# A change to a kernel

A Trainium2 kernel in raw Bass. Each change is traced through the code before it is run; then its result is given, and at the end why.

## The inputs

From the reference program:

~~~python
D_MODEL = 1024
BATCH = 1
SEQ = 512
DEPTH = 1
CHUNK = 64
Q_BLOCK = 128
N_MEM = 256
MIX_WIDTH = D_MODEL
FOX_WIDTH = MIX_WIDTH // 2
HGRN_WIDTH = MIX_WIDTH - FOX_WIDTH
FOX_HEAD_DIM = 64
FOX_HEADS = FOX_WIDTH // FOX_HEAD_DIM
HGRN_KEY_DIM = 128
HGRN_HEADS = HGRN_WIDTH // HGRN_KEY_DIM
HGRN_VAL_DIM = HGRN_WIDTH // HGRN_HEADS
X_HEADS = 4
X_HEAD_DIM = D_MODEL // X_HEADS
D_FF = 4 * D_MODEL
EPS = 1e-6
SPLITS = (FOX_WIDTH, FOX_WIDTH, FOX_WIDTH, FOX_HEADS, HGRN_WIDTH, HGRN_WIDTH, HGRN_WIDTH, HGRN_WIDTH)
IN_COLS = sum(SPLITS)
DEPTH_2 = 2
GRID_W = 64
POOL_WINDOWS = (2, 4, 8, 16)
N_POOL_GROUPS = 4
POOL_GROUP_DIM = D_MODEL // 8
POOL_DIM = N_POOL_GROUPS * POOL_GROUP_DIM
ATT_HEADS = 8
ATT_KV_HEADS = 2
ATT_HEAD_DIM = D_MODEL // 16
ATT_Q_DIM = ATT_HEADS * ATT_HEAD_DIM
ATT_KV_DIM = ATT_KV_HEADS * ATT_HEAD_DIM
ROPE_THETA = 10000.0
EVEN_IN_DIM = POOL_DIM + ATT_Q_DIM + 2 * ATT_KV_DIM
EVEN_MIX_DIM = POOL_DIM + ATT_Q_DIM
MLSTM_HEADS = 8
CONV_K = 5
def setup_inputs(seed=0):
    out = dict(first_inputs(seed))
    for name, value in second_inputs(seed + 1).items():
        if name != "x":
            out[name + "_2"] = value
    return out
def setup_inputs(seed=0):
    import zlib
    import numpy as np
    out = dict(_drawn_inputs(seed))
    spreads = {}
    factors = {'norm_mix_g': 3.332,
     'hgrn_lb_logits': 8.0,
     'hgrn_norm_g': 6.187,
     'norm_x_g': 8.0,
     'norm_mem_g': 8.0,
     'norm_ff_g': 2.985,
     'ev_b_pool_2': 6.106,
     'ev_q_gain_2': 8.0,
     'ev_k_gain_2': 8.0,
     'od_conv_b_2': 25.502}
    for name, (base, spread) in spreads.items():
        noise = np.random.default_rng([zlib.crc32(name.encode()), seed]).standard_normal(out[name].shape)
        drawn = base * np.exp(spread * noise) if base else spread * noise
        out[name] = __import__('jax').numpy.asarray(drawn.astype(out[name].dtype))
    for name, factor in factors.items():
        out[name] = (out[name] * factor).astype(out[name].dtype)
    return out
~~~

## The kernel

This version passes the check below. Parts that the changes do not touch are left out, as marked.

~~~python
from contextlib import ExitStack
import numpy as np
import concourse.bass as bass
from concourse import mybir
F32 = mybir.dt.float32
F32R = mybir.dt.float32r
BF16 = mybir.dt.bfloat16
U32 = mybir.dt.uint32
ALU = mybir.AluOpType
ACT = mybir.ActivationFunctionType
AX = mybir.AxisListType.X
P = 128
D = 1024
S = 512
KC = D // P
TB = S // P
M_MEM = 256
EPS = 1e-6
UC = 256
# ... lines 20 to 26 left out
ML_H, ML_V = 8, 128
WINDOWS = (2, 4, 8, 16)
CONV_K = 5
# ... lines 30 to 38 stand in the diff
        units.append((w, k0, kc, c0, cols, blocks))
    at = {}
    def stage(name):
        at[name] = (len(units), sum(u[5] for u in units))
    stage("in")
    for c0 in (0, 256, 512, 768):
        add("w_in", 0, KC, c0, UC)
    add("w_in", 0, KC, 1536, P, 1)
    for c0 in (1024, 1280, 2056, 2312, 1544, 1800, 3080, 3336, 2568, 2824):
        add("w_in", 0, KC, c0, UC)
    stage("out")
    for c0 in range(0, D, UC):
        add("w_out", 0, KC, c0, UC)
    stage("xkv")
    for c0 in range(0, 2 * D, UC):
        add("w_xkv", 0, KC, c0, UC)
    stage("xq")
    for c0 in range(0, D, UC):
        add("w_xq", 0, KC, c0, UC)
    stage("xo")
    for c0 in range(0, D, UC):
        add("w_xo", 0, KC, c0, UC)
    stage("ff1")
    for g in range(FF1 // D):
        for c0 in range(g * D, (g + 1) * D, UC):
            add("w1", 0, KC, c0, UC)
        for c0 in range(0, D, UC):
            add("w2", g * KC, KC, c0, UC)
    stage("ev_in")
    for c0 in (1024, 512, 768, 0, 256):
        add("ev_w_in_2", 0, KC, c0, UC)
    stage("ev_out")
    for c0 in range(0, D, UC):
        add("ev_w_out_2", 0, KC, c0, UC)
    for layer in range(2):
# ... lines 74 to 92 left out
UNITS, AT = plan()
# ... lines 94 to 105 left out
CROSS_BANK = (3, 0)
CROSS_SCORES = (4, 5, 1, 2)
# ... lines 108 to 129 left out
NORMS = {n: i for i, n in enumerate(("mix", "x", "ff1", "ev", "ff2_0", "od", "ff2_1"))}
SQ0 = {n: 8 * (i - 1) + (8 if i > NORMS["ev"] else 0) for n, i in NORMS.items() if i}
ADD0 = {n: q // 8 * 7 for n, q in SQ0.items()}
PR_RING = 4
# ... lines 134 to 139 stand in the diff
X_ORDER = (4, 0, 1, 2, 3, 6, 7, 5)
SUM_BANK = (4, 5, 6, 4, 5)
ROPE_BANK = (7, 6, 7, 4, 5)
# ... lines 143 to 145 left out
def ranges(name):
    starts = sorted(v[0] for v in AT.values())
    n = AT[name][0]
    return n, starts[starts.index(n) + 1]
# ... lines 150 to 158 left out
def bass_block_pair(nc, a, out):
    BASE = 16512
    top = [0]
    def place(name, shape, dt, offset=None):
        size = int(np.prod(shape[1:])) * (2 if dt == BF16 else 4)
        if offset is None:
            offset = top[0]
            top[0] += -(-size // 32) * 32
        return nc.alloc_sbuf_tensor_at(name, shape, dt, offset=BASE + offset), offset
# ... lines 168 to 173 left out
    uH, UHOFF = place("uH", [P, KC, S], F32R)
    uL, ULOFF = place("uL", [P, KC, S], F32R)
    cst = place("cst", [P, N_CONST, P], F32)[0]
# ... lines 177 to 183 stand in the diff
    T, TOFF = [], []
    for i in range(2):
        t, o = place(f"T{i}", [P, S], F32)
# ... lines 187 to 200 left out
    AR = top[0]
    assert BASE + AR + 57600 <= 229344, AR
    ident = cst[:, C_IDENT, :]
    ones = cst[:, C_ONES, :]
    eps = small[:, 0:1]
    nmax = small[:, 4:8]
    rsum = small[:, 8:12]
    rinv = small[:, 12:16]
# ... lines 209 to 215 stand in the diff
    mden = small[:, 64:72]
    hstat = small[:, 72:104]
    hrs = small[:, 104:136]
    nmraw = small[:, 136:140]
    warm = small[:, 140:141]
    root = small[:, 168:172]
    rootinv = small[:, 150:154]
    msq = small[:, 154:158]
    nt1 = small[:, 172:176]
    nt2 = small[:, 176:180]
    root2 = small[:, 180:184]
    nt3 = small[:, 184:188]
    fconst = small[:, 188:190]
    hnt = adab[:, 0:64]
    gm = small[:, 160:168]
    xtok = place("xtok", [P, TB, D], F32, AR)[0]
    vrow = place("vrow", [P, P], F32, AR + 16384)[0]
    brow = place("brow", [P, P], F32, AR + 16896)[0]
# ... lines 234 to 276 left out
    adaw = [place(f"adaw{i}", [P, KC, UC], F32, AR + 8192 * i)[0] for i in range(ADA_RING)]
    wacc = place("wacc", [P, UC], F32, AR + 44032)[0]
    adacc = [place(f"adacc{i}", [P, UC], F32, AR + 8192 * ADA_RING + 1024 * i)[0] for i in range(2)]
# ... lines 280 to 329 left out
    with ExitStack() as ctx:
        ps = [ctx.enter_context(nc.psum_tensor(f"ps{i}", [P, S], F32)) for i in range(8)]
# ... lines 332 to 340 left out
        cst_in, csts_in, x_in, vec_in, vec_tr, vec_cols = sem("cst_in"), sem("csts_in"), [sem(f"x_in{i}") for i in range(TB)], sem("vec_in"), sem("vec_tr"), sem("vec_cols")
        x_tr, x_cols, x_last = sem("x_tr"), sem("x_cols"), sem("x_last")
        setup, setup_d = sem("setup"), sem("setup_d")
# ... lines 344 to 359 left out
        ada_in = [sem(f"ada_in{i}") for i in range(ADA_RING)]
        ada_step = sem("ada_step")
        ada_acc, ada_mm, mod_done = sem("ada_acc"), sem("ada_mm"), sem("mod_done")
# ... lines 363 to 390 left out
        def _(sp):
# ... lines 392 to 406 left out
            def gates_everywhere(h):
                if h >= 2:
                    sp.wait_ge(mx_done, TB * (h - 1))
                sp.dma_start(fbc[h % 2][:], frows[h:h + 1, :].to_broadcast([P, S])).then_inc(f_bc[h % 2], 16)
# ... lines 411 to 427 left out
                sp.dma_start(mtok[:, mb, :], a["mem"][0, mb * P:(mb + 1) * P, :]).then_inc(mem_in, 16)
            loads(AT["out"][0] + 4, AT["ff1"][0])
# ... lines 430 to 438 stand in the diff
            load_ada(0, 0, 0)
            load_ada(0, 0, 1)
# ... lines 441 to 444 left out
            with sp.Fori(1, 3) as i:
                for u in range(8):
                    if u < 4:
                        load(n0 + u, i * 8 + (n0 + u), w1v[:, :, bass.ds(i * D + u * UC, UC)])
                    else:
                        load(n0 + u, i * 8 + (n0 + u), w2v[:, bass.ds(i * KC, KC), (u - 4) * UC:(u - 3) * UC])
# ... lines 451 to 458 left out
            sp.dma_start(icnt[:], a["icount"].rearrange("(o g) t -> o g t", o=1).to_broadcast([P, 4, S])).then_inc(ev_in, 16)
# ... lines 460 to 480 left out
            sp.dma_start(hgain[:], a["od_head_gain_2"].rearrange("o h v -> o (h v)").to_broadcast([P, D])).then_inc(gain_in, 16)
# ... lines 482 to 486 left out
            for s in range(2 * ML_H):
# ... lines 488 to 491 left out
                sp.dma_start(bcr[s % BC_RING][:], mrows[row:row + 1, :].to_broadcast([P, S])).then_inc(bc_in[s % BC_RING], 16)
# ... lines 493 to 501 left out
        def _(pool):
# ... lines 503 to 544 left out
            for half in range(2):
                nc.gpsimd.memset(gvp[:, half, :, 0:64].bitcast(F32), 0.0)
                nc.gpsimd.memset(gvp[:, half, :, 128:192].bitcast(F32), 0.0)
                nc.gpsimd.memset(gvp[:, half, :, 256:320].bitcast(F32), 0.0).then_inc(g_pad, 1)
# ... lines 549 to 569 left out
            for grp, w in enumerate(WINDOWS):
# ... lines 571 to 573 left out
                src, half = pu[:, grp, :], 1
                for lev in range(grp + 1):
# ... lines 576 to 578 left out
                    dst = pw[lev % 2]
                    nc.gpsimd.tensor_tensor(dst[:, 0:n_out], src[:, 0:n_out], src[:, half:half + n_out], ALU.add).then_inc(gstep, 1)
                    g += 1
                    src, half = dst[:], 2 * half
# ... lines 583 to 634 left out
        def _(act):
            acts = [0]
            def chain(ins):
                acts[0] += 1
                ins.then_inc(astep, 1)
                act.wait_ge(astep, acts[0])
# ... lines 641 to 660 left out
            def highs_and_squares(n, name, b, first=0, gain=None, raw=None):
                def raw_highs(js):
                    if raw is not None:
                        q0, dst, scale = raw
                        for j in js:
                            nc.scalar.activation(dst[:, j, :], xT[:, j, :], ACT.Identity, scale=scale(j)).then_inc(op_hi, 1)
# ... lines 667 to 680 left out
            def roots(name):
                act.wait_ge(sum_done, NORMS[name])
                act.wait_ge(inv_done, NORMS[name])
                nc.scalar.activation(root, ps[6][:, 0:4], ACT.Sqrt, bias=eps, scale=1.0 / D).then_inc(root_done, 1)
# ... lines 685 to 699 left out
            def attention(kind, beside={}):
# ... lines 701 to 704 left out
                for s in range(ns + 7 + late):
# ... lines 706 to 725 left out
                    for o in outputs(kind, s - 5 - late):
                        act.wait_ge(pv_done, c["pv0"] + (o + 1 if kind == "cross" else 2 * o + 2))
                        nc.scalar.activation(uH[:, c["col0"] + o, :], ps[OUT_BANK[kind] + o % 2][:], ACT.Copy).then_inc(op_hi, 1)
            def cross_attention():
# ... lines 730 to 732 left out
                for s in range(ns + 8):
# ... lines 734 to 751 left out
                    if s >= 9 and s % 2 == 1:
                        o = (s - 9) // 2
                        act.wait_ge(pv_done, pv0 + o + 1)
                        nc.scalar.activation(uH[:, o, :], ps[CROSS_BANK[o % 2]][:], ACT.Copy).then_inc(op_hi, 1)
            def grid_attention(beside):
                step0 = ATT["grid"]["step0"]
                ns = GA_H * TB
                for s in range(ns + 10):
# ... lines 760 to 783 left out
                    if s >= 16 and s % 8 == 0:
                        o = s // 8 - 2
                        act.wait_ge(g_out, o + 1)
                        nc.scalar.activation(uH[:, 4 + o, :], gout[:], ACT.Copy).then_inc(op_hi, 1)
# ... lines 788 to 790 left out
            def fox_attention():
                ns = FOX_H * TB
                for s in range(ns + 7):
# ... lines 794 to 816 left out
                    if s == 27:
                        act.wait_ge(blk_taken, TAKEN[FOX_FILL[0] + 12])
                        nc.scalar.activation(gq[:], gq[:], ACT.Silu).then_inc(h_act, 1)
                        nc.scalar.activation(gg[:], gg[:], ACT.Silu).then_inc(h_act, 1)
# ... lines 821 to 826 left out
                    for o in outputs("fox", s - 5):
                        act.wait_ge(pv_done, 2 * o + 2)
                        nc.scalar.activation(uH[:, o, :], ps[o % 2][:], ACT.Copy).then_inc(op_hi, 1)
# ... lines 830 to 851 left out
            def first_decays(x):
                if x == 0:
                    decays_high(0)
# ... lines 855 to 861 stand in the diff
                src = a[name]
                nd = len(src.shape)
                flat = {1: "a -> a", 2: "a b -> (a b)", 3: "a b c -> (a b c)"}[nd]
                src = src if nd == 1 else src.rearrange(flat)
                act.dma_start(vrow[r0:r0 + count, :], src.rearrange("(r m) -> r m", m=P)).then_inc(vec_in, 16)
            for name, r0 in (("ev_q_gain_2", V_QG), ("ev_k_gain_2", V_KG)):
# ... lines 868 to 873 stand in the diff
            nc.scalar.activation(warm, eps, ACT.Sqrt)
            for tb in range(TB):
                act.wait_ge(x_in[tb], 16)
                chain(nc.scalar.activation(xdump[:], xtok[:, tb, :], ACT.Square, accum_out=msq[:, tb:tb + 1]))
            nc.scalar.activation(root, msq, ACT.Sqrt, bias=eps, scale=1.0 / D).then_inc(root_done, 1)
            high(0)
            for x in (6, 7):
                act.wait_ge(x_tr, x + 1)
                nc.scalar.activation(xT[:, X_ORDER[x], :], ps[X_ORDER[x]][:], ACT.Copy).then_inc(x_last, 1)
# ... lines 883 to 889 stand in the diff
                o, scale = x % 4, FOX_D ** -0.5 if x < 4 else 1.0
                act.wait_ge(blk_done, x + 1)
                nc.scalar.activation((qe, ke)[x // 4][o][0:64, :], ps[x % 4][0:64, :], ACT.Copy, scale=scale)
                nc.scalar.activation((qd, kdd)[x // 4][o][64:128, :], ps[x % 4][64:128, :], ACT.Copy, scale=scale).then_inc(f_hi, 1)
            for u in range(FOX_UNIT):
# ... lines 895 to 900 left out
                if u == 5:
# ... lines 902 to 904 left out
                    nc.scalar.activation(frow[1][:], frow[1][:], ACT.Ln, bias=ones[0:FOX_H, 0:1]).then_inc(f_l, 1)
# ... lines 906 to 941 left out
            nc.scalar.activation(mstat[:, 4:6], mstat[:, 0:2], ACT.Sqrt, bias=eps, scale=1.0 / D).then_inc(m_root, 1)
# ... lines 943 to 1041 left out
            def pool_high(j):
# ... lines 1043 to 1046 left out
                nc.scalar.activation(T[j % 2][:], ps[3 * (j % 2)][:], ACT.Identity, bias=cols[:, V_BPOOL + j:V_BPOOL + j + 1],
                                     scale=cols[:, V_SPOOL + j:V_SPOOL + j + 1]).then_inc(op_t, 1)
# ... lines 1049 to 1051 left out
            def gated_ffn(layer):
# ... lines 1053 to 1056 left out
                def pair(p, i=None):
# ... lines 1058 to 1060 left out
                    for c in range(2):
                        act.wait_ge(blk_done, add(None if i is None else i * 24, b + c + 1))
                        act.wait_ge(blk_taken, add(taken, TAKEN[b] - 1 + c))
                        nc.scalar.activation(R[c][:], ps[(b + c) % 4][:], ACT.Silu).then_inc(silu_done, 1)
# ... lines 1065 to 1070 left out
                for c in range(2):
                    act.wait_ge(r_scaled, 2 * layer + c + 1)
                    nc.scalar.activation(R[c][:], R[c][:], ACT.Silu, bias=fconst[:, c:c + 1]).then_inc(silu_done, 1)
# ... lines 1074 to 1103 left out
            def conv_silus(js):
                for j in js:
                    act.wait_ge(c_y, j + 1)
                    nc.scalar.activation(cy[:, j, :], cy[:, j, :], ACT.Silu).then_inc(c_silu, 1)
# ... lines 1108 to 1121 left out
            nc.scalar.activation(Frow[:], Frow[:], ACT.Ln, bias=ones[0:64, 0:1]).then_inc(r_ln, 1)
# ... lines 1123 to 1183 left out
        def _(dve):
            steps = [0]
            def chain(ins):
                steps[0] += 1
                ins.then_inc(dstep, 1)
                dve.wait_ge(dstep, steps[0])
            def norm_add(name, j, twice=False):
                for g in range(2 if twice else 1):
                    q = SQ0[name] + (2 * j + g if twice else j)
                    acc = (ssum, gsum)[g]
# ... lines 1194 to 1196 left out
                    if j == 0:
                        nc.vector.tensor_copy(acc[:], sq[q % 2][:]).then_inc(sq_added, 1)
                    else:
                        dve.wait_ge(sq_added, ADD0[name] + q - SQ0[name])
                        nc.vector.tensor_tensor(acc[:], acc[:], sq[q % 2][:], ALU.add).then_inc(sq_added, 1)
# ... lines 1202 to 1331 left out
            def grid_attention(beside):
                step0 = ATT["grid"]["step0"]
                ns = GA_H * TB
                for s in range(ns + 10):
# ... lines 1336 to 1366 left out
                    if s >= 17 and s % 8 == 1:
                        o = s // 8 - 2
                        low_op(Q0["ev_mix"] + MIX_OUT[o], uL[:, 4 + o, :], gout[:], uH[:, 4 + o, :])
            def fox_attention(beside):
                ns = FOX_H * TB
                for s in range(ns + 8):
# ... lines 1373 to 1387 left out
                    for o in outputs("fox", s - 6):
                        low_op(Q0["mix"] + o, uL[:, o, :], ps[o % 2][:], uH[:, o, :])
            nc.vector.memset(eps, EPS).then_inc(setup_d, 1)
            for x, j in enumerate(X_ORDER[:KC - 2]):
                dve.wait_ge(x_tr, x + 1)
                nc.vector.tensor_copy(xT[:, j, :], ps[j][:]).then_inc(x_cols, 1)
# ... lines 1394 to 1400 stand in the diff
            for x, _ in enumerate(normed_steps("mix", col(V_MIX), Q0["mix_norm"])):
                if x == 1:
                    dve.wait_ge(x_last, 2)
            dve.wait_ge(csts_in, 16)
            nc.vector.tensor_copy(identb[:], ident).then_inc(setup_d, 1)
            nc.vector.tensor_copy(causalb[:], cst[:, C_CAUSAL, :]).then_inc(setup_d, 1)
            dve.sem_inc(ada_acc, ADA_RING)
            dve.sem_inc(mod_done, 1)
            l0, l1 = cols[:, V_LB:V_LB + 4], cols[:, V_LB + 4:V_LB + 8]
            chain(nc.vector.tensor_tensor(lbt[:, 8:12], l0, l1, ALU.max))
            chain(nc.vector.tensor_tensor(lbt[:, 0:4], l0, lbt[:, 8:12], ALU.subtract))
# ... lines 1412 to 1417 stand in the diff
            chain(nc.vector.tensor_scalar(omlb, lb, -1.0, 1.0, ALU.mult, ALU.add))
            chain(nc.vector.tensor_scalar(small[:, 148:149], cols[:, V_QG:V_QG + 1], GA_SCALE, None, ALU.mult))
            n, b = AT["in"]
            for o in range(4):
                dve.wait_ge(f_hi, o + 1)
                for dst, half in ((qe[o][64:128, :], slice(0, 64)), (qd[o][0:64, :], slice(64, 128))):
                    high = (qe, qd)[half.start // 64][o][half, :]
                    ins = nc.vector.scalar_tensor_tensor(out=dst, in0=ps[o][half, :], scalar=FOX_D ** -0.5, in1=high.bitcast(F32),
# ... lines 1426 to 1434 left out
            def take_half(b, dst, c0, half, width=UC):
                take(b, dst[:, 2 * half:2 * half + 2, c0:c0 + width],
                     ps[bank(b)][:, 0:2 * width].rearrange("p (a c) -> p a c", a=2))
            def take_tokens(b, dst, c0, width=UC):
                for half in range(2):
                    take_half(b + half, dst, c0, half, width)
# ... lines 1441 to 1446 left out
            nc.vector.tensor_tensor_scan(frow[0][:], ones[0:FOX_H, 0:1].to_broadcast([FOX_H, S]), frow[2][:], 0.0,
# ... lines 1448 to 1569 left out
            steps_x = normed_steps("x", col(V_X), Q0["x_norm"])
# ... lines 1571 to 1577 left out
            for u in range(8):
                for c in range(2):
# ... lines 1580 to 1582 left out
                    else:
                        cs = slice((u - 4) * UC, (u - 3) * UC)
                        take_split(bb, xv[0][:, c, cs], xv[1][:, c, cs], ps[bb % 4][:, 0:UC])
# ... lines 1586 to 1590 left out
            for j in range(KC):
                dve.wait_ge(blk_done, b + j + 1)
                nc.vector.tensor_scalar(uH[:, j, :], ps[(b + j) % 4][:], 1.0 / 16, None, ALU.mult).then_inc(x_hi, 1)
                his[0] += 1
                dve.wait_ge(x_hi, his[0])
                nc.vector.scalar_tensor_tensor(out=uL[:, j, :], in0=ps[(b + j) % 4][:], scalar=1.0 / 16, in1=uH[:, j, :].bitcast(F32),
                                               op0=ALU.mult, op1=ALU.subtract).then_inc(blk_taken, 1)
            cross_attention()
            n, b = AT["xo"]
# ... lines 1600 to 1614 stand in the diff
                              beside={0: lambda: conditioning(0, 0, 0), 4: lambda: conditioning(0, 0, 1)})
            inverse_root("ff1")
            dve.wait_ge(bc_done, NORMS["ff1"] + 1)
            chain(nc.vector.tensor_copy(ssum[:], ps[4][:]))
            for _ in normed_steps("ff1", col(V_FF), Q0["ff1_norm"], to=(uH, uL)):
# ... lines 1620 to 1624 left out
            def shift_products(n, shift, ks=range(KC)):
                dve.wait_ge(raw_in[n % 2], 16 * (n // 2 + 1))
                for k in ks:
                    if k == 0:
                        chain(nc.vector.tensor_scalar(wacc[:], raw[n % 2][:, 0, :], shift(0), None, ALU.mult))
                    else:
                        ins = nc.vector.scalar_tensor_tensor(out=wacc[:], in0=raw[n % 2][:, k, :], scalar=shift(k), in1=wacc[:],
                                                             op0=ALU.mult, op1=ALU.add)
                        if k < KC - 1:
                            chain(ins)
                        else:
# ... lines 1636 to 1642 stand in the diff
                done = (4, 7)[layer]
                dve.wait_ge(mod_done, done)
                half = slice(48 * layer, 48 * layer + 48)
                nc.vector.tensor_scalar(modp[:, half], mod[:, half], 1.0, None, ALU.add).then_inc(mod_done, 1)
# ... lines 1647 to 1926 left out
            def heads_out(h, d):
# ... lines 1928 to 1935 left out
                for i in range(TB):
                    num = ps[6 + i // 2][:, (i % 2) * 129:(i % 2) * 129 + ML_V]
                    dst = hs[:, i, h * P:(h + 1) * P]
# ... lines 1939 to 1949 left out
            def normed_head(h):
# ... lines 1951 to 1956 left out
                nc.vector.tensor_tensor(x, x, r.rearrange("p (t o) -> p t o", o=1).to_broadcast([P, TB, P]), ALU.mult).then_inc(n_h, 1)
# ... lines 1958 to 1995 left out
            for o in range(2 * TB):
                tb, half = o // 2, o % 2
                dve.wait_ge(o_tr, o + 1)
                nc.vector.tensor_copy(otok[:, tb, half * 512:(half + 1) * 512], ps[4 + o % 4][:]).then_inc(o_cp, 1)
        @block.tensor
        def _(pe):
# ... lines 2002 to 2019 left out
            def feature_unit(n, xh, xl, tokens=S, need=None, i=None, du=0, dt=0, ds=0, beside=None, between=None, whole=False, inside=None):
                units, taken, silus = (None,) * 3 if i is None else (i * du, i * dt, i * ds)
                unit_ready(n, units)
                kc = UNITS[n][2]
                blocks = range(UNITS[n][5])
                def chunk(c, k):
                    cs = slice(c * P, (c + 1) * P)
                    ins = parts(ps[(BLOCK0[n] + c) % 4][:, 0:tokens], (wH[n % 2][:, k, cs], wL[n % 2][:, k, cs]),
                                (xh[:, k, :], xl[:, k, :]), k == 0, k == kc - 1)
                    if k == kc - 1:
                        ins.then_inc(blk_done, 1)
                if need is None:
                    for c in blocks:
                        if c and between is not None:
                            between()
                        bank_free(BLOCK0[n] + c, taken, silus)
                        for k in range(kc):
                            if c == 0 and k == kc // 2:
                                unit_whole(n, units)
                            if inside is not None:
                                inside(c, k)
                            chunk(c, k)
                else:
                    for c in blocks:
                        bank_free(BLOCK0[n] + c, taken, silus)
                    for k in range(kc):
                        if beside is not None:
                            beside(k)
                        pe.wait_ge(op_lo if whole else op_hi, need(k))
                        if k == kc // 2:
                            unit_whole(n, units)
                        for c in blocks:
                            cs = slice(c * P, (c + 1) * P)
                            for w in (wH, wL):
                                nc.tensor.matmul(ps[(BLOCK0[n] + c) % 4][:, 0:tokens], w[n % 2][:, k, cs], xh[:, k, :],
                                                 start=w is wH and k == 0, stop=False)
                        pe.wait_ge(op_lo, need(k))
                        for c in blocks:
                            cs = slice(c * P, (c + 1) * P)
                            ins = nc.tensor.matmul(ps[(BLOCK0[n] + c) % 4][:, 0:tokens], wH[n % 2][:, k, cs], xl[:, k, :],
                                                   start=False, stop=k == kc - 1)
                            if k == kc - 1:
                                ins.then_inc(blk_done, 1)
# ... lines 2063 to 2105 left out
            def attention(kind):
                c = ATT[kind]
                ns = c["heads"] * TB
                if kind == "cross":
                    pe.wait_ge(blk_taken, TAKEN[BLOCK0[AT["xo"][0]]])
                def scores(g, h, i):
                    hp, blk, ts = (h % 2) * 64, h // 2, slice(i * P, (i + 1) * P)
                    dst = ps[4 + g % 2]
# ... lines 2114 to 2168 left out
            def cross_attention():
# ... lines 2170 to 2173 left out
                def scores(s):
                    g, h, i = step0 + s, s // TB, s % TB
                    dst, ts = ps[CROSS_SCORES[s % 4]][:, 0:M_MEM], slice(i * P, (i + 1) * P)
                    pe.wait_ge(ex_done, g - 3)
                    if s == 2:
                        pe.wait_ge(blk_taken, TAKEN[BLOCK0[AT["xo"][0]]] - 2)
# ... lines 2180 to 2196 left out
                def values(h, x):
                    cc, m = x // 2, x % 2
                    if x == 0:
                        pe.wait_ge(pt_done, step0 + TB * h + TB)
                        pe.wait_ge(x_pl, TB * h + TB)
                        if h == 0:
                            pe.wait_ge(blk_taken, TAKEN[BLOCK0[AT["xo"][0]]])
                    if m == 0 and h:
                        pe.wait_ge(op_lo, q0 + 2 * (h - 1) + cc + 1)
                    dst, cs = ps[CROSS_BANK[cc]][:], slice(h * UC + cc * P, h * UC + (cc + 1) * P)
# ... lines 2207 to 2211 left out
                def output_chunk(k):
# ... lines 2213 to 2219 left out
                    for cb in range(2):
                        b, cs = BLOCK0[n] + cb, slice(cb * P, (cb + 1) * P)
# ... lines 2222 to 2257 left out
            def grid_attention():
# ... lines 2259 to 2279 left out
                def values(h, j):
# ... lines 2281 to 2290 left out
                    dst = ps[1 + h // 2 % 2]
                    first, last = h % 2 == 0 and j == 0, h % 2 == 1 and j == TB - 1
                    nc.tensor.matmul(dst[:], gvp[:, 0, j, c0:c0 + P], gpH[h % 2][:, j, :], start=first, stop=False)
                    nc.tensor.matmul(dst[:], gvp[:, 0, j, c0:c0 + P], gpL[h % 2][:, j, :], start=False, stop=False)
                    ins = nc.tensor.matmul(dst[:], gvp[:, 1, j, c0:c0 + P], gpH[h % 2][:, j, :], start=False, stop=last)
# ... lines 2296 to 2309 left out
            def chunk_transpose(tb, j):
                ins = nc.tensor.transpose(ps[j][:, tb * P:(tb + 1) * P], xtok[:, tb, j * P:(j + 1) * P], ident)
                if tb == TB - 1:
                    ins.then_inc(x_tr, 1)
            for tb in range(TB):
                pe.wait_ge(x_in[tb], 16)
                for j in X_ORDER[:KC - 1]:
                    chunk_transpose(tb, j)
            pe.wait_ge(vec_in, 16 * 19)
            nc.tensor.transpose(ps[5][:, 0:V_ROWS], vrow[0:V_ROWS, :], ident[0:V_ROWS, 0:V_ROWS]).then_inc(vec_tr, 1)
            nc.tensor.transpose(ps[5][:, 128:224], brow[0:96, :], ident[0:96, 0:96]).then_inc(vec_tr, 1)
            pe.wait_ge(vec_cols, 2)
            for tb in range(TB):
                chunk_transpose(tb, X_ORDER[KC - 1])
            pe.sem_inc(ada_mm, 2)
            pe.wait_ge(x_cols, 1)
            norm_broadcast("mix")
            pe.wait_ge(x_cols, 3)
            n = AT["in"][0]
            feature_unit(n, hnH, hnL, need=chunks_of(Q0["mix_norm"]))
# ... lines 2330 to 2344 left out
            for u in range(2, 5):
                feature_unit(n + u, hnH, hnL)
            for u in range(5, FOX_UNIT):
                token_unit(n + u, hnH, hnL)
            def recurrence_units():
                for u in range(FOX_UNIT, AT["out"][0]):
                    unit_ready(u)
                    unit_whole(u)
                    for c in range(2):
                        b = BLOCK0[u] + c
                        bank_free(b)
                        for k in range(2 * KC if u >= FOX_UNIT + 6 else KC):
# ... lines 2357 to 2364 left out
                            else:
                                cs = slice(c * P, (c + 1) * P)
# ... lines 2367 to 2373 left out
            def fox_attention():
# ... lines 2375 to 2377 left out
                for s in range(ns + 4):
                    if s < ns:
# ... lines 2380 to 2383 left out
                        dst = ps[4 + s % 2]
# ... lines 2385 to 2388 left out
                        nc.tensor.matmul(dst[:, ts], identb[:], causalb[:], start=False, stop=True).then_inc(sc_done, 1)
# ... lines 2390 to 2412 left out
            def decays(h, x):
                if x == "T":
# ... lines 2415 to 2420 left out
                    for c in range(TB):
                        cs = slice(c * P, (c + 1) * P)
# ... lines 2423 to 2425 left out
                dst = ps[4 + (x + 1) % 2]
# ... lines 2427 to 2444 left out
            def head_out(h):
# ... lines 2446 to 2450 left out
                for c in range(TB):
                    cs = slice(c * P, (c + 1) * P)
# ... lines 2453 to 2458 left out
            for h in range(HG_H):
                for l in range(8):
# ... lines 2461 to 2466 left out
                    for c in range(TB):
                        cs = slice(c * P, (c + 1) * P)
# ... lines 2469 to 2494 left out
            def output_chunks(u, ks):
                n = AT["out"][0] + u
                for k in ks:
# ... lines 2498 to 2501 left out
                    for c in range(2):
                        cs = slice(c * P, (c + 1) * P)
# ... lines 2504 to 2523 left out
            def memory_transposes(half):
                pe.wait_ge(m_n, 2)
                for j in range(4 * half, 4 * half + 4):
                    if j >= 4:
                        pe.wait_ge(op_lo, Q0["mem"] + j - 3)
                    for mb in range(2):
                        ins = nc.tensor.transpose(ps[4 + j % 4][:, mb * P:(mb + 1) * P], mtok[:, mb, j * P:(j + 1) * P], ident)
# ... lines 2531 to 2533 left out
            for u in range(1, 4):
                if u == 1:
                    output_chunks(1, range(KC // 2, KC))
                else:
                    feature_unit(n + u, uH, uL, between=lambda: memory_transposes(u - 2))
            n = AT["xkv"][0]
            for u in range(8):
                if u < 4:
                    feature_unit(n + u, memH, memL, M_MEM, need=chunks_of(Q0["mem"]) if u == 0 else None)
# ... lines 2543 to 2547 left out
                    norm_broadcast("x")
            for u, n in enumerate(range(*ranges("xq"))):
# ... lines 2550 to 2565 stand in the diff
            def shift_sums(i, at=7):
                pe.wait_ge(wc_done, i + 1)
                for c in range(2):
                    ins = nc.tensor.matmul(ps[at][:, c:c + 1], wacc[:, c * P:(c + 1) * P], ones[:, 0:1], start=True, stop=True)
                ins.then_inc(wc_mm, 1)
            def sums_inside(layer, i, u, chunkwise):
                if u == 0:
                    return {}
                if chunkwise:
                    return {"beside": lambda k: conditioning_sums(layer, i, u - 1) if k == KC // 2 else None}
                return {"between": lambda: conditioning_sums(layer, i, u - 1)}
            def squared_relu(i, last=False, first=False):
                for u in range(8):
                    inside = {} if last or first and u < 3 else sums_inside(0, i, u, u == 4)
                    if first and u == 0:
                        feature_unit(n0, hnH, hnL, need=chunks_of(Q0["ff1_raw"]), beside=norm_beside("ff1"))
                    elif first and u == 1:
                        feature_unit(n0 + 1, uH, uL, need=chunks_of(Q0["ff1_norm"]), beside=None)
                    elif u < 4:
                        feature_unit(n0 + u, uH, uL, i=i, du=8, dt=16, **inside)
                    else:
                        feature_unit(n0 + u, hnH, hnL, need=(lambda k: i * 8 + (Q0["ff1_u"] + k + 1)) if u == 4 else None,
                                     i=i, du=8, dt=16, **inside)
                if not last:
                    conditioning_sums(0, i, 7)
# ... lines 2591 to 2629 left out
            feature_unit(n, uH, uL, need=chunks_of(Q0["ev_raw"]), beside=roots_beside)
            feature_unit(n + 1, hnH, hnL, need=chunks_of(Q0["ev_norm"]), beside=first_root_beside)
            feature_unit(n + 2, hnH, hnL, between=lambda: head_norm_sums((0, 1, 2)))
            rotations((0,))
            pe.wait_ge(e_first, 2)
            for tb in range(TB):
                ins = nc.tensor.transpose(ps[4][:, tb * P:(tb + 1) * P], evf[:, tb * P:(tb + 1) * P], ident)
            ins.then_inc(v_tr, 1)
            feature_unit(n + 3, hnH, hnL, between=lambda: head_norm_sums((3, 4)))
# ... lines 2639 to 2642 left out
            feature_unit(n + 4, hnH, hnL, between=keys_twice, inside=scores_inside)
# ... lines 2644 to 2649 left out
                nc.tensor.matmul(ps[3 * (j % 2)][:], wpool[:, j, :], pd[:, j, :], start=True, stop=True).then_inc(p_mm, 1)
            grid_attention()
            pe.wait_ge(g_sc, GA_H // 2)
# ... lines 2653 to 2659 stand in the diff
            def gated_ffn(layer):
# ... lines 2661 to 2674 stand in the diff
                            feature_unit(n0 + u, uH, uL, need=chunks_of(Q0[name + "_norm"]) if i == 0 and u == 1 else None,
                                         i=i, du=12, dt=16, ds=8, **inside)
                        else:
                            feature_unit(n0 + u, hnH, hnL, need=(lambda k: i * 8 + (q0 + k + 1)) if u == 8 else None,
                                         i=i, du=12, dt=16, ds=8, **inside)
                    if layer == 0:
                        conditioning_sums(1, i, 11)
                for u in range(24, 30):
                    feature_unit(n0 + u, uH, uL)
                for u in range(30, 34):
                    feature_unit(n0 + u, hnH, hnL, need=chunks_of(q0 + 16) if u == 30 else None)
# ... lines 2686 to 2691 left out
            feature_unit(n, uH, uL, need=chunks_of(Q0["od_raw"]), beside=root_and_shift_beside)
            for u in range(1, 4):
                feature_unit(n + u, hnH, hnL, need=chunks_of(Q0["od_norm"]) if u == 1 else None)
            feature_unit(n + 4, hnH, hnL)
            for u in range(5, 10):
                token_unit(n + u, hnH, hnL)
                if u == 5:
                    pe.wait_ge(blk_taken, TAKEN[BLOCK0[n + 4] + 1])
                    for half in range(2):
                        ins = nc.tensor.matmul(ps[4 + half][0:64, :], cst[96:128, C_GSEL, half * 64:(half + 1) * 64],
                                               grow[96:128, :], start=True, stop=True)
                    ins.then_inc(r_sel, 1)
                if u == 8:
                    pe.wait_ge(r_rows, 1)
                    for tb in range(TB):
                        ins = nc.tensor.transpose(ps[6][:, tb * 64:(tb + 1) * 64], irow[:, tb * P:(tb + 1) * P], ident[0:64, 0:64])
# ... lines 2708 to 2730 left out
            def out_rows(h, d):
# ... lines 2732 to 2736 left out
                for i in range(TB):
                    dst = ps[6 + i // 2][:, (i % 2) * 129:(i % 2) * 129 + 129]
# ... lines 2739 to 2786 left out
            for u, n in enumerate(range(*ranges("od_out"))):
                feature_unit(n, uH, uL, need=chunks_of(Q0["od_mix"]) if u == 0 else None,
                             beside=transposes_beside if u == 0 else None,
                             between=(lambda: shift_sums(3)) if u == 3 else None)
            gated_ffn(1)
            pe.wait_ge(blk_taken, TAKEN[-1])
            for o in range(2 * TB):
                tb, half = o // 2, o % 2
# ... lines 2795 to 2799 left out
def constants():
# ... lines 2801 to 2803 left out
    half = np.arange(P) // 64
# ... lines 2805 to 2856 left out
~~~

## The check

Each version is built for the chip and then run in the instruction-level simulator with its race detector on. The run must end, and the outputs must be finite and agree with the reference within bounds. A version can fail by a data race, a semaphore race, a deadlock, NaN or inf, wrong values, a read of memory that it has not written, or a refusal by the build. The simulator fills memory that was never written with NaN and refuses most reads of bytes that still belong to an earlier tile.

## Change 1, to the kernel above

~~~diff
--- before.py
+++ after.py
@@ -30,9 +30,9 @@
 NEG = -1.0e30
 C_IDENT, C_ONES, C_HALF, C_ROT, C_DUP0, C_DUP1, C_GSEL, C_CAUSAL = range(8)
 N_CONST = 8
-V_MIX, V_X, V_MEM, V_FF, V_FINAL, V_LB, V_HG, V_C, V_BPOOL, V_SPOOL, V_CW, V_CB, V_QG, V_KG = (
-    0, 8, 16, 24, 32, 40, 48, 49, 57, 61, 65, 105, 113, 114)
-V_ROWS = 115
+V_MIX, V_X, V_MEM, V_FF, V_FINAL, V_LB, V_HG, V_BPOOL, V_SPOOL, V_CW, V_CB, V_QG, V_KG = (
+    0, 8, 16, 24, 32, 40, 48, 49, 53, 57, 97, 105, 106)
+V_ROWS = 107
 def plan():
     units = []
     def add(w, k0, kc, c0, cols, blocks=2):
@@ -134,6 +134,8 @@
 BC_RING = 4
 MIX_BANK = (4, 5, 4, 5, 4, 5, 6, 7)
 ADA_RING = 4
+QUAD = 4
+QROWS = P // QUAD
 ADA_GROUP = (8, 12)
 GA_SCALE = 64 ** -0.5
 HEAD_ORDER = (4, 0, 1, 2, 3)
@@ -177,7 +179,7 @@
     identb = place("identb", [P, P], BF16)[0]
     causalb = place("causalb", [P, P], BF16)[0]
     cols = place("cols", [P, P], F32)[0]
-    adab = place("adab", [P, 96], F32)[0]
+    adab = place("adab", [P, 96 + D // QROWS], F32)[0]
     mod = place("mod", [P, 96], F32)[0]
     modp = place("modp", [P, 96], F32)[0]
     small = place("small", [P, 192], F32)[0]
@@ -209,7 +211,8 @@
     lb = small[:, 16:20]
     omlb = small[:, 20:24]
     lbt = small[:, 24:40]
-    condc = small[:, 40:48]
+    condq = adab[:, 96:96 + D // QROWS]
+    quarter = small[:, 50:50 + QUAD]
     fbias = small[:, 48:49]
     gbias = small[:, 49:50]
     mstat = small[:, 56:64]
@@ -430,9 +433,12 @@
             def load_ada(layer, i, m):
                 group = ADA_GROUP[layer]
                 sp.wait_ge(ada_acc, i * group + (24 * layer + m + 1))
-                adav = a["ada_w_2"][layer].rearrange("(k p) n -> p k n", p=P)
-                sp.dma_start(adaw[m % ADA_RING][:], adav[:, :, bass.ds(i * (group * UC) + m * UC, UC)]).then_inc(
-                    ada_in[m % ADA_RING], 16)
+                adav = a["ada_w_2"][layer].rearrange("(k r) n -> r k n", r=QROWS)
+                x, c0 = m % QUAD, (m - m % QUAD) * UC
+                for g in range(QUAD):
+                    sp.dma_start(adaw[m % ADA_RING][g * QROWS:(g + 1) * QROWS, :, :],
+                                 adav[:, x * KC:(x + 1) * KC, bass.ds(i * (group * UC) + (c0 + g * UC), UC)]).then_inc(
+                                     ada_in[m % ADA_RING], 16)
             n0 = AT["ff1"][0]
             w1v, w2v = weight_view("w1"), weight_view("w2")
             sp.wait_ge(op_lo, Q0["x_att"] + 8)
@@ -855,7 +861,7 @@
                 for g in {2: (0, 1), 3: (2, 3), 4: (4, 5), 5: (6, 7), 6: (8,)}.get(x, ()):
                     decay(0, g)
             rows = [("norm_mix_g", V_MIX, 8), ("norm_x_g", V_X, 8), ("norm_mem_g", V_MEM, 8), ("norm_ff_g", V_FF, 8),
-                    ("final_norm_g", V_FINAL, 8), ("hgrn_lb_logits", V_LB, 8), ("hgrn_norm_g", V_HG, 1), ("c_2", V_C, 8),
+                    ("final_norm_g", V_FINAL, 8), ("hgrn_lb_logits", V_LB, 8), ("hgrn_norm_g", V_HG, 1),
                     ("ev_b_pool_2", V_BPOOL, 4), ("ev_pool_scale_2", V_SPOOL, 4), ("od_conv_w_2", V_CW, 40),
                     ("od_conv_b_2", V_CB, 8)]
             for name, r0, count in rows:
@@ -868,6 +874,8 @@
                 for half in range(2):
                     act.dma_start(vrow[r0:r0 + 1, half * 64:half * 64 + 64], a[name][0:1, :]).then_inc(vec_in, 16)
             act.dma_start(brow[0:96, :], a["ada_b_2"].rearrange("l (r m) -> (l r) m", m=P)).then_inc(vec_in, 16)
+            act.dma_start(brow[96:128, :].rearrange("k (g r) -> k g r", g=QUAD),
+                          a["c_2"].rearrange("a (k r) -> k a r", r=QROWS).to_broadcast([D // QROWS, QUAD, QROWS])).then_inc(vec_in, 16)
             act.dma_start(fbias[0:8, :], a["fox_f_bias"].rearrange("a b -> b a")).then_inc(vec_in, 16)
             act.dma_start(gbias[96:128, :], a["od_gate_b_2"].rearrange("a b -> b a")).then_inc(vec_in, 16)
             act.wait_ge(setup_d, 1)
@@ -883,7 +891,7 @@
             norm_highs(Q0["mix_norm"])
             high(1)
             act.wait_ge(vec_cols, 2)
-            nc.scalar.activation(condc, cols[:, V_C:V_C + 8], ACT.Silu).then_inc(setup, 1)
+            nc.scalar.activation(condq, condq, ACT.Silu).then_inc(setup, 1)
             act.wait_ge(dstep, LB_SHIFTED)
             nc.scalar.activation(lbt[:, 8:16], lbt[:, 0:8], ACT.Exp).then_inc(setup, 1)
             def heads_high(x):
@@ -1394,7 +1402,7 @@
                 if x == 2:
                     dve.wait_ge(vec_tr, 2)
                     nc.vector.tensor_copy(cols[:, 0:V_ROWS], ps[5][:, 0:V_ROWS]).then_inc(vec_cols, 1)
-                    nc.vector.tensor_copy(adab[:], ps[5][:, 128:224]).then_inc(vec_cols, 1)
+                    nc.vector.tensor_copy(adab[:], ps[5][:, 128:256]).then_inc(vec_cols, 1)
                     dve.wait_ge(vec_cols, 2)
                     inverse_root("mix")
             dve.wait_ge(x_cols, KC - 2)
@@ -1412,6 +1420,9 @@
             chain(nc.vector.tensor_tensor(lbt[:, 4:8], l1, lbt[:, 8:12], ALU.subtract))
             assert steps[0] == LB_SHIFTED
             dve.wait_ge(setup, 2)
+            chain(nc.vector.memset(quarter, 0.0))
+            for g in range(QUAD):
+                chain(nc.vector.memset(quarter[g * QROWS:(g + 1) * QROWS, g:g + 1], 1.0))
             chain(nc.vector.tensor_tensor(lbt[:, 0:4], lbt[:, 8:12], lbt[:, 12:16], ALU.add))
             chain(nc.vector.reciprocal(lbt[:, 4:8], lbt[:, 0:4]))
             chain(nc.vector.tensor_tensor(lb, lbt[:, 8:12], lbt[:, 4:8], ALU.mult))
@@ -1600,15 +1611,22 @@
             dve.wait_ge(setup, 1)
             def conditioning(layer, i, m):
                 group = ADA_GROUP[layer]
-                acc = adacc[m % 2][:]
-                dve.wait_ge(ada_in[m % ADA_RING], i * (16 * group // ADA_RING) + 16 * (24 * layer // ADA_RING + m // ADA_RING + 1))
-                dve.wait_ge(ada_mm, i * group + (24 * layer + m + 1))
+                q, x = m // QUAD, m % QUAD
+                acc = adacc[q % 2][:]
+                dve.wait_ge(ada_in[m % ADA_RING],
+                            i * (16 * QUAD * group // ADA_RING) + 16 * QUAD * (24 * layer // ADA_RING + m // ADA_RING + 1))
+                if x:
+                    dve.wait_ge(ada_acc, i * group + (24 * layer + m + ADA_RING))
+                else:
+                    dve.wait_ge(ada_mm, i * (group // QUAD) + (24 * layer // QUAD + q + 1))
                 for k in range(KC):
-                    if k == 0:
-                        ins = nc.vector.tensor_scalar(acc, adaw[m % ADA_RING][:, 0, :], condc[:, 0:1], None, ALU.mult)
+                    by = condq[:, x * KC + k:x * KC + k + 1]
+                    if k:
+                        dve.wait_ge(ada_step, i * (7 * group) + (7 * (24 * layer + m) + k))
+                    if x == 0 and k == 0:
+                        ins = nc.vector.tensor_scalar(acc, adaw[m % ADA_RING][:, 0, :], by, None, ALU.mult)
                     else:
-                        dve.wait_ge(ada_step, i * (7 * group) + (7 * (24 * layer + m) + k))
-                        ins = nc.vector.scalar_tensor_tensor(out=acc, in0=adaw[m % ADA_RING][:, k, :], scalar=condc[:, k:k + 1],
+                        ins = nc.vector.scalar_tensor_tensor(out=acc, in0=adaw[m % ADA_RING][:, k, :], scalar=by,
                                                              in1=acc, op0=ALU.mult, op1=ALU.add)
                     ins.then_inc(ada_acc if k == KC - 1 else ada_step, 1)
             residual_and_sums(b, "ff1", raw=(Q0["ff1_raw"], hnH, hnL, col(V_FF)),
@@ -1636,7 +1654,8 @@
                             ins.then_inc(wc_done, 1)
             def modulations(layer, i):
                 n = 2 * ADA_GROUP[layer]
-                dve.wait_ge(ada_mm, i * (n // 2) + (24 * layer + n // 2 + 2))
+                quads = n // (2 * QUAD)
+                dve.wait_ge(ada_mm, i * quads + (24 * layer // QUAD + quads + 2))
                 at = bass.ds(i * n + 48 * layer, n)
                 nc.vector.tensor_tensor(mod[:, at], ps[5][:, 0:n], adab[:, at], ALU.add).then_inc(mod_done, 1)
             def plus_one(layer):
@@ -2550,16 +2569,20 @@
                 feature_unit(n, hnH, hnL, need=chunks_of(Q0["x_norm"]) if u == 0 else None)
             cross_attention()
             def conditioning_sums(layer, i, m):
-                group = ADA_GROUP[layer]
+                if m % QUAD < QUAD - 1:
+                    return
+                group, q = ADA_GROUP[layer], m // QUAD
                 pe.wait_ge(ada_acc, i * group + (24 * layer + m + 1 + ADA_RING))
-                if m == 0:
+                if q == 0:
                     pe.wait_ge(mod_done, i + (1, 5)[layer])
-                nc.tensor.matmul(ps[5][:, 2 * m:2 * m + 1], adacc[m % 2][:, 0:P], ones[:, 0:1], start=True, stop=True)
-                nc.tensor.matmul(ps[5][:, 2 * m + 1:2 * m + 2], adacc[m % 2][:, P:UC], ones[:, 0:1],
-                                 start=True, stop=True).then_inc(ada_mm, 1)
-            for u, n in tuple(enumerate(range(*ranges("xo"))))[1:]:
-                feature_unit(n, uH, uL,
-                             between=(lambda: conditioning_sums(0, 0, u - 2)) if u >= 2 else None)
+                for half in range(2):
+                    cs = slice(half * P, (half + 1) * P)
+                    dst = ps[5][:, 2 * QUAD * q:2 * QUAD * (q + 1)].rearrange("p (g h) -> p h g", h=2)[:, half, :]
+                    ins = nc.tensor.matmul(dst, adacc[q % 2][:, cs], quarter, start=True, stop=True)
+                ins.then_inc(ada_mm, 1)
+            for n in range(*ranges("xo")):
+                if n > AT["xo"][0]:
+                    feature_unit(n, uH, uL)
             n0, b0 = AT["ff1"]
             def norm_beside(name):
                 return lambda k: norm_sum(name) if k == 2 else norm_broadcast(name) if k == 4 else None
@@ -2653,7 +2676,6 @@
             def mixed(k):
                 return Q0["ev_mix"] + max((MIX_POOL + MIX_OUT)[:k + 1]) + 1
             def sums_ahead():
-                conditioning_sums(1, 0, 0)
                 shift_sums(1)
             for u, n in enumerate(range(*ranges("ev_out"))):
                 feature_unit(n, uH, uL, need=mixed if u == 0 else None, whole=True, between=sums_ahead if u == 3 else None)
@@ -2661,14 +2683,11 @@
                 name = f"ff2_{layer}"
                 n0, b0 = AT[name]
                 q0 = Q0[name + "_u"]
-                def late_sums():
-                    conditioning_sums(1, 0, 2)
-                    conditioning_sums(1, 0, 3)
                 for i in range(2):
                     for u in range(12):
                         inside = sums_inside(1, i, u, u == 8) if layer == 0 else {}
                         if layer == 0 and i == 0 and u < 5:
-                            inside = {3: {"between": lambda: conditioning_sums(1, 0, 1)}, 4: {"between": late_sums}}.get(u, {})
+                            inside = {4: {"between": lambda: conditioning_sums(1, 0, 3)}}.get(u, {})
                         if i == 0 and u == 0:
                             feature_unit(n0, hnH, hnL, need=chunks_of(Q0[name + "_raw"]), beside=norm_beside(name))
                         elif u < 8:
~~~

### Trace

1. The hunks, in order.
   - V_ table: V_C goes, later rows shift down, V_ROWS becomes 107.
   - QUAD = 4 and QROWS = 32 are added.
   - `adab` grows from 96 to 128 columns.
   - `condq` is `adab[:, 96:128]`; `quarter` is `small[:, 50:54]`; `condc` goes.
   - `load_ada` issues four DMAs per slot, each a 32-partition band, so `ada_in` rises by 64.
   - ACT vector loads: the `c_2` row of `vrow` goes, and a DMA into `brow[96:128, :]` comes.
   - Silu now works on `condq` in place.
   - The DVE copy into `adab` reads `ps[5][:, 128:256]` instead of `128:224`.
   - DVE memsets fill `quarter`.
   - `conditioning` accumulates four loads into one `adacc`, with new waits on `ada_in`, `ada_acc` and `ada_mm`.
   - `modulations` gets new `ada_mm` thresholds.
   - `conditioning_sums` acts only at m % 4 == 3, with two matmuls to `ps[5]`.
   - The xo loop, `sums_ahead` and the `late_sums` calls change.

2. Row table. The starts 0, 8, 16, 24, 32, 40 and 48 are kept. After V_HG (1 row) come BPOOL at 49 (4 rows), SPOOL at 53 (4), CW at 57 (40), CB at 97 (8), QG at 105 and KG at 106. The total is 107. The vector transpose uses `vrow[0:V_ROWS, :]` and fills `ps[5][:, 0:107]`, below column 128. This is consistent.

3. Does PE still wait for the right number of loads? `pe.wait_ge(vec_in, 16 * 19)`. Before: 12 rows, 4 gain halves, brow, fbias and gbias make 19. After: 11 rows, 4, brow, the new c load and 2 make 19. The count holds, so `brow[96:128, :]` has landed by then.

4. Small columns. `quarter` takes 50 to 53, between `gbias` at 49 and `mstat` at 56, and no printed slice crosses them. `hnt = adab[:, 0:64]` does not reach `condq`. The memset bands start at partitions 0, 32, 64 and 96, and are chained behind the whole-tile zero. `adab` grows by 128 bytes per partition; the space total cannot be formed from the printed lines, but the growth is small.

5. Load layout. `adav` is [32, 32, n]. For m = 1, x = 1 and c0 = 0, band g gets k-chunks 8 to 15 and columns g*256 onward. For m = 7, x = 3 and c0 = 1024, it gets chunks 24 to 31. Partition g*32 + r therefore needs c[kk*32 + r] in `condq[:, kk]`. The new DMA puts c[k*32 + r] in `brow[96 + k, g*32 + r]`, so a transpose of rows 96 to 127 would give exactly that.

6. Who transposes those rows? The DVE line is now `nc.vector.tensor_copy(adab[:], ps[5][:, 128:256])`. The producer on PE is `nc.tensor.transpose(ps[5][:, 128:224], brow[0:96, :], ident[0:96, 0:96]).then_inc(vec_tr, 1)`. No hunk touches this line: between the DVE `modulations` hunk and the PE hunk at 2550 there is none, and the transpose stands at about line 2317. So 96 input rows yield 96 output columns, 128 to 223. Columns 224 to 255 of bank 5 are outside it.

7. Could something else have written bank 5 at columns 224 to 255 by then? The x transposes before this point run over `X_ORDER[:KC - 1]` = 4, 0, 1, 2, 3, 6, 7, so bank 5 is skipped. `chunk_transpose(tb, X_ORDER[KC - 1])`, which does write `ps[5]` including those columns (tb = 1 covers 128 to 255), comes after `pe.wait_ge(vec_cols, 2)`. The second vec_cols increment is the copy itself, so those writes follow the read. Apart from the transpose of `vrow` and its copy, the other bank 5 users printed (such as shift, conditioning, attention) come later still. Only PE, ACT and DVE can write PSUM, by the Trainium skill's PSUM page; no printed ACT or DVE line writes bank 5 this early. Lines 2296 to 2309 are partly left out and no claim rests on them. On the printed code, columns 224 to 255 are unwritten when the copy reads them: 32 columns on all 128 partitions.

8. Where it leads. These columns become `adab[:, 96:128]`, which is `condq`. ACT then runs Silu on them, and every product in `conditioning` uses `condq[:, x * KC + k:...]` as its scalar. If the read itself were let through, the NaN fill would spread through `adacc`, `mod` and the output. The read comes before any of that.

9. The remaining protocol. Seeds: `ada_acc` 4, `ada_mm` 2.
   - Layer 0, m = 0 waits for ada_mm >= 1 and m = 4 for >= 2; at i = 1, m = 0 needs 1*2 + 0 + 1 = 3, the first quad's sum, which frees `adacc[0]`.
   - For x > 0, m = 1 waits for ada_acc >= 5, exactly the end of m = 0. `ada_step` at m = 7, k = 7 waits for 56, meeting 7*7 + 7.
   - The `ada_in` wait for m = 4 is 16*4*2 = 128, two whole loads of slot 0. The four DMAs in one slot share a semaphore, but the wait takes the total of all of them, so partial counts cannot satisfy it.
   - PE at m = 3 waits for ada_acc >= 8, that is, four conditionings plus four.
   - `modulations(0, 0)` wants 2 + 2 = 4 and gets two sums plus the seed. Layer 1, i = 0 wants 6 + 3 + 2 = 11 = 2 + 6 + 3.

10. Sum sites. Layer 0, first pass: u = 4 gives m = 3 through `beside` at k = 4, and the call with 7 follows the loop. Layer 1, i = 0: u = 4 gives 3, u = 8 gives 7, and the final 11 follows, so no quad is lost. With `between` and two blocks, the call runs once. The output view puts (q, g, half) at 8q + 2g + half, matching blocks 4q + g; `quarter` selects each 32-row band. These shapes are [128,128] by [128,4] into a stepped [128,4]. Each matmul is a complete sum, so the shared bank's `first_mm` clears cost nothing: the page on PSUM says bits, not data, are cleared.

11. Weighing. The scheme's counts agree, but the transpose was left at 96 rows while the copy was widened to 128 columns. The missing producer is met on every schedule, in the setup phase, before any conditioning work. The forecast is a read of PSUM that was never written, with NaN in the outputs as the follow-on if that read is not stopped.

Verdict before the run: it reads memory that it has not written, or goes out of bounds (chance of passing: 4 in 100).

### Result

The version read memory that it had not written, or went out of bounds.

~~~text
RuntimeError: Attempt to read data for psum tensor ps5 (id: 6) accessed memory that's partially uninitialized
~~~

## Trying a fix

Steps 6 and 7 found this fault. The message's `ps5` is bank `ps[5]`: the widened copy reads columns 128 to 255, while the transpose of `brow[0:96, :]` writes only 128 to 223. The partially uninitialized part is columns 224 to 255, which should carry `condq`.

~~~diff
--- before.py
+++ after.py
@@ -2337,5 +2337,5 @@
             pe.wait_ge(vec_in, 16 * 19)
             nc.tensor.transpose(ps[5][:, 0:V_ROWS], vrow[0:V_ROWS, :], ident[0:V_ROWS, 0:V_ROWS]).then_inc(vec_tr, 1)
-            nc.tensor.transpose(ps[5][:, 128:224], brow[0:96, :], ident[0:96, 0:96]).then_inc(vec_tr, 1)
+            nc.tensor.transpose(ps[5][:, 128:256], brow[:], ident).then_inc(vec_tr, 1)
             pe.wait_ge(vec_cols, 2)
             for tb in range(TB):
~~~

The transpose now writes every column that the copy reads, and rows 96 to 127 of `brow` give `condq` the layout of step 5. All 19 loads are waited for already, and no count or space changes. The risk is a second fault so far hidden: the four banded loads, the new `ada_acc` and `ada_mm` thresholds, or a left-out line that uses `small[:, 50:54]` or the old sum schedule. Their printed counts agree, so a pass is likely. Chance of passing: 85 in 100.

The patched version passed the check.

The run confirms that the widened transpose removes the unwritten read, and that the rest of the change passes the check in the simulator; the patched version was not run on a chip. The patch cures the fault by supplying the missing rows. It keeps the whole change and adds no wait. The single hunk was tested alone, and the printed code shows no other place to mend.

## Why change 1 failed

The rule comes from the check: a version can fail by a read of memory that it has not written, as here by the DVE copy's read of `ps[5]`. Before the change the transpose wrote 96 columns and the copy into `adab` took the same 96, which kept these lines safe.

A chip would be harmed (not run): the Trainium skill's PSUM page says that data persists from earlier kernels, so `condq` would come from stale values or zeros instead of c, and the modulation would be wrong without an error.

The trace in hindsight. Steps 6 and 7 decided it: the untouched transpose against the wider copy, with the other printed writes of bank 5's columns 224 to 255 ordered after it. One aside in step 7 is wrong: it lists shift among the printed users of bank 5, but the printed calls of `shift_sums` take the default `at=7`, so they write bank 7; nothing rests on it.

The numbers recount: V_ROWS 107; `vec_in` 11 + 4 + 1 + 1 + 2 = 19; `ada_in` 128 for the second load of slot 0; `ada_step` 56 for m = 7, k = 7; `ada_mm` 4 and 11 for `modulations`.

Step 7 rests nothing on the left-out lines between 2296 and 2309; the message and the repair together bear out that no line wrote the missing columns in time. Step 4's unsummed space total is settled by the kernel building, and the patched version bears out the counts of steps 9 and 10 in the simulator.

To carry over. When a change appends rows to a staging tile and widens the copy that reads the transposed result, check that the transpose between them was widened too, by counting its output columns against the columns copied.
